# A change to a kernel

A Trainium2 kernel in Tile. Each change is traced through the code before it is run; then its result is given, and at the end why.

## The inputs

From the reference program:

~~~python
D_MODEL = 2048
BATCH = 1
SEQ = 256
DEPTH = 1
HEAD_DIM = 128
N_ATTN_HEADS = 8
ATTN_WIDTH = N_ATTN_HEADS * HEAD_DIM
CONV_CHANNELS = D_MODEL - ATTN_WIDTH
CONV_GROUPS = 8
MIX_WIDTH = ATTN_WIDTH + CONV_CHANNELS
IN_COLS = 3 * ATTN_WIDTH + 2 * CONV_CHANNELS
MOBA_BLOCK = 256
MOBA_TOPK = 3
Q_CHUNK = 64
CONV_WIDTH = 31
D_FF = 4 * D_MODEL
RMS_EPS = 1e-6
LN_EPS = 1e-5
DEPTH_2 = 2
GRID_W = 64
CTX_LEN = 256
HALF_DIM = HEAD_DIM // 2
AXIS_FREQS = HEAD_DIM // 4
ROPE_THETA = 10000.0
N_HEADS_A = 8
N_KV_A = 2
N_HEADS_B = 8
N_KV_B = 2
G_A = N_HEADS_A // N_KV_A
G_B = N_HEADS_B // N_KV_B
Q_BLOCK = 128
WINDOW = 128
BAND = Q_BLOCK + 2 * WINDOW
ATTN_SCALE = HEAD_DIM ** -0.5
NEG_INF = -1e30
Q_W = (N_HEADS_A + N_HEADS_B) * HEAD_DIM
KV_A_W = N_KV_A * HEAD_DIM
KV_B_W = N_KV_B * HEAD_DIM
KV_W = 2 * KV_A_W + 2 * KV_B_W
ATTN_WIDTH_2 = Q_W
EVEN_IN = Q_W + KV_W + ATTN_WIDTH_2
POOL_WIDTH = D_MODEL
POOL_SIZES = (2, 4, 8, 16)
N_POOL_GROUPS = len(POOL_SIZES)
EPS = 1e-6
def setup_inputs(seed=0):
    out = dict(first_inputs(seed))
    for name, value in second_inputs(seed + 1).items():
        if name != "x":
            out[name + "_2"] = value
    return out
def setup_inputs(seed=0):
    import zlib
    import numpy as np
    out = dict(_drawn_inputs(seed))
    spreads = {}
    factors = {'g_mix_pre': 2.945,
     'b_glu': 3.598,
     'ln_conv_g': 3.406,
     'ln_conv_b': 4.214,
     'g_mix_post': 3.649,
     'g_ffn_pre': 4.186,
     'g_ffn_post': 4.714,
     'ev_mod_b_2': 3.235,
     'ev_pre_g_2': 5.105,
     'ev_post_g_2': 22.478,
     'ev_q_norm_2': 8.0,
     'ev_k_norm_2': 8.0,
     'ev_sink_2': 8.0,
     'od_mod_b_2': 4.494,
     'od_pre_g_2': 4.745,
     'od_post_g_2': 23.053,
     'od_pool_scale_2': 3.255}
    for name, (base, spread) in spreads.items():
        noise = np.random.default_rng([zlib.crc32(name.encode()), seed]).standard_normal(out[name].shape)
        drawn = base * np.exp(spread * noise) if base else spread * noise
        out[name] = __import__('jax').numpy.asarray(drawn.astype(out[name].dtype))
    for name, factor in factors.items():
        out[name] = (out[name] * factor).astype(out[name].dtype)
    return out
~~~

## The kernel

This version passes the check below. Parts that the changes do not touch are left out, as marked.

~~~python
import math
from contextlib import ExitStack
import numpy as np
import concourse.bass as bass
import concourse.tile as tile
from concourse import mybir
from concourse._compat import with_exitstack
F32 = mybir.dt.float32
F32R = mybir.dt.float32r
BF16 = mybir.dt.bfloat16
AF = mybir.ActivationFunctionType
OP = mybir.AluOpType
AX = mybir.AxisListType
P = 128
S = 256
KT = 16
DH = 128
SCALE = DH ** -0.5
N_TAPS = 31
PAD = N_TAPS - 1
POOLS = (2, 4, 8, 16)
PCOLS = [
# ... lines 23 to 27 left out
POFF = {}
# ... lines 29 to 32 left out
PTOT = _o
class WUnit:
    def __init__(self, src, pe, post=None, side=None):
        self.src, self.pe, self.post, self.side = src, pe, post, side
class Call:
    def __init__(self, fn, flush=True):
        self.fn, self.flush = fn, flush
@with_exitstack
def tile_net(ctx: ExitStack, tc: tile.TileContext, xT, ctxT, prm, cst, cstb,
# ... lines 42 to 45 left out
    big = ctx.enter_context(tc.tile_pool(name="big", bufs=1))
    wraw = ctx.enter_context(tc.tile_pool(name="wraw", bufs=RAWB))
    wsp = ctx.enter_context(tc.tile_pool(name="wsp", bufs=HLB))
    tp = ctx.enter_context(tc.tile_pool(name="tp", bufs=4))
    sm = ctx.enter_context(tc.tile_pool(name="sm", bufs=2))
    psm = ctx.enter_context(tc.tile_pool(name="psm", bufs=4, space=bass.MemoryType.PSUM))
    pss = ctx.enter_context(tc.tile_pool(name="pss", bufs=2, space=bass.MemoryType.PSUM))
    pst = ctx.enter_context(tc.tile_pool(name="pst", bufs=1, space=bass.MemoryType.PSUM))
    psv = ctx.enter_context(tc.tile_pool(name="psv", bufs=1, space=bass.MemoryType.PSUM))
    drm = ctx.enter_context(tc.tile_pool(name="drm", bufs=1, space=bass.MemoryType.DRAM))
    ctx.enter_context(tc.manual_schedule())
    hT = big.tile([P, KT, S], F32, name="hT")
    G = big.tile([P, KT, S], F32, name="G")
    opA = (big.tile([P, KT, S], F32R, name="Ahi"), big.tile([P, KT, S], F32R, name="Alo"))
    opB = (big.tile([P, KT, S], F32R, name="Bhi"), big.tile([P, KT, S], F32R, name="Blo"))
    prmt = big.tile([P, PTOT], F32, name="prmt")
    cstt = big.tile([P, 128 + 512], F32, name="cstt")
    cstbt = big.tile([P, 128 + 1024], BF16, name="cstbt")
    ones = big.tile([P, P], F32, name="ones")
    eps6 = big.tile([P, 1], F32, name="eps6")
    eps5 = big.tile([P, 1], F32, name="eps5")
    def par(n, i=None, j=None):
        o, e = POFF[n]
        if i is None:
            return prmt[:, o:e]
        return prmt[:, o + i:o + (i + 1 if j is None else j)]
# ... lines 72 to 82 left out
    def bc2(t):
        return t[:, None, :].to_broadcast([P, 2, S])
    def tmp(name="t"):
        return tp.tile([P, 2, S], F32, tag="t", name=name)
    bg = []
    side = []
    st = {"credit": 0.0, "rate": 0.0}
    def pump(amount):
        st["credit"] = min(st["credit"] + amount, 4.0)
        while bg and st["credit"] > 0:
            c, f = bg.pop(0)
            st["credit"] -= c
            f()
    def flush_bg():
        while bg:
            bg.pop(0)[1]()
        st["credit"] = 0.0
    def add_side(gen, delay=0):
        side.append([delay, gen])
    def step_sides():
        for s in list(side):
            if s[0] > 0:
                s[0] -= 1
                continue
            try:
                s[0] = next(s[1]) or 0
            except StopIteration:
                side.remove(s)
    def drain_sides():
        while side:
            step_sides()
# ... lines 114 to 116 left out
    def load_to(n):
        while ptr["load"] <= min(n, len(units) - 1):
            i = ptr["load"]
            raws[i] = wraw.tile([P, 1024], F32, tag="raw", name="raw")
            nc.sync.dma_start(raws[i], units[i].src)
            ptr["load"] += 1
    def split_upto(n):
        while ptr["split"] <= min(n, len(units) - 1):
            i = ptr["split"]
            load_to(i)
            r = raws.pop(i)
            hi = wsp.tile([P, 1024], F32R, tag="hi", name="hi")
            lo = wsp.tile([P, 1024], F32R, tag="lo", name="lo")
            a.activation(hi, r, AF.Copy)
            v.tensor_sub(lo, r, hi)
            splits[i] = (hi, lo)
            ptr["split"] += 1
    def rstd_from(acc, name, n=2048.0):
        ps = pst.tile([P, S], F32, tag="st", name="ps_" + name)
        pe.matmul(ps, ones, acc[:, 0], start=True, stop=False)
        pe.matmul(ps, ones, acc[:, 1], start=False, stop=True)
        sd = sm.tile([P, S], F32, tag="sd", name="sd_" + name, bufs=1)
        a.activation(sd, ps, AF.Sqrt, scale=1.0 / n, bias=eps6)
        r = sm.tile([P, S], F32, tag="rstd", name="r_" + name)
        v.reciprocal(r, sd)
        return r
    def split_to(dst, idx, src):
        a.activation(dst[0][:, idx], src, AF.Copy)
        v.tensor_sub(dst[1][:, idx], src, dst[0][:, idx])
    def mm_half(ps, hi, lo, X, k0, first, last, n=8):
        for j in range(n):
            pe.matmul(ps, hi[:, j], X[0][:, k0 + j], start=first and j == 0, stop=False)
            pe.matmul(ps, hi[:, j], X[1][:, k0 + j], start=False, stop=False)
        for j in range(n):
            pe.matmul(ps, lo[:, j], X[0][:, k0 + j], start=False, stop=last and j == n - 1)
    def kn8(t):
        return t.rearrange("p (k n) -> p k n", k=8)
    def gemm_pairs(W, X, tiles, evac, h0=0, ramp=False):
        items = []
        i0 = 0
        if ramp:
            box = {}
            def part(q, h):
                def f(hi, lo):
                    if h == 0:
                        box[q] = psm.tile([P, 2, S], F32, tag="mm", name="mmr")
                    mm_half(box[q][:, 0], kn8(hi), kn8(lo), X, 8 * h, h == 0, h == 1)
                return f
            def fin(q):
                def f():
                    evac(q // 2, box[q][:, 0:1], q % 2)
                return f
            for h in range(2):
                for q in range(4):
                    items.append(WUnit(W[tiles[q], h0 + h], part(q, h), fin(q) if h else None))
            i0 = 2
        for i in range(i0, len(tiles) // 2):
            box2 = {}
            for q in range(2):
                for h in range(2):
                    def f(hi, lo, q=q, h=h, box2=box2):
                        if q == 0 and h == 0:
                            box2["ps"] = psm.tile([P, 2, S], F32, tag="mm", name="mm")
                        mm_half(box2["ps"][:, q], kn8(hi), kn8(lo), X, 8 * h, h == 0, h == 1)
                    def post(i=i, box2=box2):
                        evac(i, box2["ps"], None)
                    items.append(WUnit(W[tiles[2 * i + q], h0 + h], f,
                                       post if (q == 1 and h == 1) else None))
        return items
    def rng(i, q):
        return slice(2 * i, 2 * i + 2) if q is None else slice(2 * i + q, 2 * i + q + 1)
    items = []
    pools = {}
    def open_pool(name):
        def f():
            cm = tc.tile_pool(name=name, bufs=1)
            pools[name] = (cm, cm.__enter__())
        return Call(f, False)
    def close_pool(name):
        def f():
            pools[name][0].__exit__(None, None, None)
        return Call(f, False)
    def pool(name):
        return pools[name][1]
    z = {}
    def start():
# ... lines 203 to 208 left out
        for n, shp in (("V", [P, 2, 1024]), ("hp", [P, 8, PAD + S]), ("y", [P, 8, S])):
            z[n] = p1.tile(shp, F32, name=n)
        v.memset(z["hp"][:, :, 0:PAD], 0.0)
        z["hbg"] = sm.tile([P, 8], F32, tag="hbg", name="hbg", bufs=1)
# ... lines 213 to 219 left out
        acc = sm.tile([P, 2, S], F32, tag="acc", name="acc_x", bufs=1)
# ... lines 221 to 228 left out
    def x_stats():
        acc = z["acc_x"]
        z["rx"] = rstd_from(acc, "x")
        ps = pst.tile([P, 2], F32, tag="st", name="ps_xt")
        for t in range(2):
            for j in range(2):
                pe.matmul(ps[:, t:t + 1], acc[:, j, t * P:(t + 1) * P], ones[:, 0:1], start=j == 0, stop=j == 1)
        z["rxt"] = sm.tile([P, 2], F32, tag="rxt", name="rxt", bufs=1)
        a.activation(z["rxt"], ps, AF.Sqrt, scale=1.0 / 2048.0, bias=eps6)
        v.reciprocal(z["rxt"], z["rxt"])
    def conv_taps(c0):
        hp, y = z["hp"], z["y"]
        wo = POFF["w_dw"][0]
        def tap(c, j):
            def f():
                w = prmt[:, wo + c * N_TAPS + j:wo + c * N_TAPS + j + 1]
                if j == 0:
                    v.tensor_scalar(y[:, c], hp[:, c, 0:S], w, par("b_dw", c), op0=OP.mult, op1=OP.add)
                else:
                    v.scalar_tensor_tensor(y[:, c], hp[:, c, j:j + S], w, y[:, c], op0=OP.mult, op1=OP.add)
            return f
# ... lines 250 to 252 left out
    def u_evac(i, ps, q):
        t = tmp("ut")
        v.tensor_tensor(t, ps, bc2(z["rx"]), op=OP.mult)
        sg = tmp("us")
        a.activation(sg[:, 0], t[:, 1], AF.Tanh, scale=0.5, bias=z["hbg"][:, i:i + 1])
        a.activation(sg[:, 0], sg[:, 0], AF.Copy, scale=0.5, bias=0.5)
        v.scalar_tensor_tensor(z["hp"][:, i, PAD:], t[:, 0], par("b_glu", i), sg[:, 0], op0=OP.add, op1=OP.mult)
        if i % 2 == 1:
            conv_taps(i - 1)
    def v_units(blk):
        box = {}
        res = []
        for u in range(8):
            def f(hi, lo, u=u):
                if u == 0:
                    box["ps"] = [psm.tile([P, 512], F32, tag="mm", name="mmv") for _ in range(2)]
                h3, l3 = (t.rearrange("p (k n) -> p k n", k=2) for t in (hi, lo))
                for j in range(2):
                    k = 2 * u + j
                    for t in range(2):
                        sl = slice(t * P, (t + 1) * P)
                        ps = box["ps"][t]
                        pe.matmul(ps, opA[0][:, k, sl], h3[:, j], start=k == 0, stop=False)
                        pe.matmul(ps, opA[0][:, k, sl], l3[:, j], start=False, stop=False)
                        pe.matmul(ps, opA[1][:, k, sl], h3[:, j], start=False, stop=k == KT - 1)
            def post():
                for t in range(2):
                    a.activation(z["V"][:, t, blk * 512:(blk + 1) * 512], box["ps"][t], AF.Copy,
                                 scale=z["rxt"][:, t:t + 1])
                if blk == 1:
                    z["v1"] = True
            res.append(WUnit(w_v[blk, u], f, post if u == 7 else None))
        return res
    def attn1(h, q, k, hh):
        slope = 2.0 ** (-(h + 1))
        sc = pss.tile([P, 2, S], F32, tag="sc", name="sc")
# ... lines 289 to 292 left out
        m = sm.tile([P, 4], F32, tag="m", name="m", bufs=4)
# ... lines 294 to 304 left out
        pt = pst.tile([P, 3, P], F32, tag="st", name="pt")
# ... lines 306 to 313 left out
        V = z["V"]
        pv = psv.tile([P, S], F32, tag="pv", name="pv")
# ... lines 316 to 320 left out
    def qk_evac(i, ps, q):
        pr, isk = i // 2, i % 2
        t = pool("p1").tile([P, 2, S], F32, tag="k" if isk else "q", name="qk", bufs=2)
# ... lines 324 to 334 left out
    def ln_conv():
        y = z["y"]
        sq = z["hp"]
        def tree(src, acc):
            v.tensor_add(acc, src[:, 0:2], src[:, 2:4])
            v.tensor_add(acc, acc, src[:, 4:6])
            v.tensor_add(acc, acc, src[:, 6:8])
        def ssum(acc):
            ps = pst.tile([P, S], F32, tag="st", name="ps_ln")
            pe.matmul(ps, ones, acc[:, 0], start=True, stop=False)
            pe.matmul(ps, ones, acc[:, 1], start=False, stop=True)
            return ps
        acc = sm.tile([P, 2, S], F32, tag="acc", name="lna", bufs=1)
# ... lines 348 to 350 left out
        mu = sm.tile([P, S], F32, tag="sd", name="mu", bufs=1)
# ... lines 352 to 355 left out
        acc2 = sm.tile([P, 2, S], F32, tag="acc", name="lnb", bufs=1)
# ... lines 357 to 359 left out
        sd = sm.tile([P, S], F32, tag="sd", name="sdl", bufs=1)
        a.activation(sd, ps, AF.Sqrt, scale=1.0 / 1024.0, bias=eps5)
        r = sm.tile([P, S], F32, tag="rstd", name="rl")
# ... lines 363 to 375 left out
    def out_half_units(h):
        res = []
        for i in range(8):
            box = {}
            for q in range(2):
                def f(hi, lo, q=q, box=box):
                    if q == 0:
                        box["ps"] = psm.tile([P, 2, S], F32, tag="mm", name="mmo")
                    mm_half(box["ps"][:, q], kn8(hi), kn8(lo), opB, 8 * h, True, True)
                def post(i=i, box=box):
                    Gi = G[:, 2 * i:2 * i + 2]
                    if h == 0:
                        a.activation(Gi, box["ps"], AF.Copy)
                    else:
                        v.tensor_add(Gi, Gi, box["ps"])
                        post_sq(i, Gi, Gi, par("g_mix_post"))
                res.append(WUnit(w_out[2 * i + q, h], f, post if q == 1 else None))
        return res
    def post_sq(i, src, dst, g, q=None):
        if i == 0 and not q:
            z["acc"] = sm.tile([P, 2, S], F32, tag="acc", name="acc", bufs=1)
        if q is None:
            if i == 0:
                a.activation(z["acc"], src, AF.Square)
            else:
                t = tmp("sq")
                a.activation(t, src, AF.Square)
                v.tensor_add(z["acc"], z["acc"], t)
            for j in range(2):
                a.activation(dst[:, j], src[:, j], AF.Copy, scale=g[:, 2 * i + j:2 * i + j + 1])
        else:
            if i == 0:
                a.activation(z["acc"][:, q], src[:, 0], AF.Square)
            else:
                t = tmp("sq")
                a.activation(t[:, 0], src[:, 0], AF.Square)
                v.tensor_add(z["acc"][:, q], z["acc"][:, q], t[:, 0])
            a.activation(dst[:, 0], src[:, 0], AF.Copy, scale=g[:, 2 * i + q:2 * i + q + 1])
    def mix_post():
        r = rstd_from(z["acc"], "mix")
        g = par("g_ffn_pre")
        for j in range(8):
            sl = slice(2 * j, 2 * j + 2)
            t = tmp("mt")
            v.tensor_tensor(t, G[:, sl], bc2(r), op=OP.mult)
            v.tensor_add(hT[:, sl], hT[:, sl], t)
            for k in (2 * j, 2 * j + 1):
                a.activation(opA[0][:, k], hT[:, k], AF.Copy, scale=g[:, k:k + 1])
                v.scalar_tensor_tensor(opA[1][:, k], hT[:, k], g[:, k:k + 1], opA[0][:, k],
                                       op0=OP.mult, op1=OP.subtract)
            a.activation(G[:, sl], hT[:, sl], AF.Square)
    def h_stats():
        acc = sm.tile([P, 2, S], F32, tag="acc", name="acc_h", bufs=1)
        v.tensor_add(acc, G[:, 0:2], G[:, 2:4])
        for j in range(2, 8):
            v.tensor_add(acc, acc, G[:, 2 * j:2 * j + 2])
        z["rh"] = rstd_from(acc, "h")
    def rate(x):
        return Call(lambda: st.update(rate=x), False)
    items.append(open_pool("p1"))
    items.append(Call(start, False))
    items.append(rate(1.15))
    u_tiles = [t for i in range(8) for t in (i, 8 + i)]
    uu = gemm_pairs(w_in[16:32], opA, u_tiles, u_evac)
    items += uu[:2] + [Call(x_stats, False)] + uu[2:]
    items += v_units(0)
    qk_tiles = [t for i in range(4) for t in (2 * i, 2 * i + 1, 8 + 2 * i, 9 + 2 * i)]
    items += gemm_pairs(w_in[0:16], opA, qk_tiles, qk_evac)
    items += v_units(1)
    half0 = out_half_units(0)
    def start_ln():
        drain_sides()
        bg.append((1.0, lambda: add_side(ln_conv())))
    items.append(Call(start_ln))
    items += half0
    def end_ln():
        flush_bg()
        drain_sides()
    items.append(Call(end_ln))
    items += out_half_units(1)
    items.append(Call(mix_post))
    items.append(close_pool("p1"))
    mods = {}
    def silu_cols(name, dst):
        t = sm.tile([P, 16], F32, tag="sc16", name="sc16")
        a.activation(t, par(name), AF.Tanh, scale=0.5)
        v.scalar_tensor_tensor(dst, t, 1.0, par(name), op0=OP.add, op1=OP.mult)
        v.tensor_scalar(dst, dst, 0.5, None, op0=OP.mult)
    def mod_jobs(W, grp, who, pname, key, mbn, nbuf):
        hold = {}
        seq = [(b, k) for b in range(2) for k in range(KT)]
        def load(n):
            if n < len(seq):
                b, k = seq[n]
                t = pool(pname).tile([P, 1024], F32, tag="mraw", name="mraw", bufs=nbuf)
                o = grp * 2048 + b * 1024
                nc.gpsimd.dma_start(t, W[k * P:(k + 1) * P, o:o + 1024])
                hold[n] = t
        def unit(n):
            def f():
                b, k = seq[n]
                if n == 0:
                    for w in who:
                        mods[key, w, grp] = big.tile([P, 16], F32, name=f"mc_{key}_{w}_{grp}")
                    for q in range(nbuf):
                        load(q)
                t = hold.pop(n)
                for w in who:
                    if k == 0:
                        hold[w] = pool(pname).tile([P, 1024], F32, tag="macc" + w, name="macc")
                    ac = hold[w]
                    s = z["silu_" + w][:, k:k + 1]
                    if k == 0:
                        v.tensor_scalar(ac, t, s, None, op0=OP.mult)
                    else:
                        v.scalar_tensor_tensor(ac, t, s, ac, op0=OP.mult, op1=OP.add)
                load(n + nbuf)
                if k == KT - 1:
                    for w in who:
                        add_side(fin(w, b, hold[w]), 1)
            return f
        def fin(w, b, ac):
            ps = pst.tile([P, 512], F32, tag="st", name="ps_mod")
            for q in range(2):
                pe.matmul(ps[32 * q:32 * q + 32, :], ones[:, 0:32], ac[:, 512 * q:512 * q + 512],
                          start=True, stop=True)
            row = tp.tile([P, 512], F32, tag="t", name="mrow")
            a.activation(row[0:64], ps[0:64], AF.Copy)
            d = drm.tile([2, 512], F32, name=f"md_{key}_{w}_{grp}_{b}")
            nc.gpsimd.dma_start(d, row[0:64:32, :])
            col = mods[key, w, grp]
            nc.gpsimd.dma_start(col[:, 8 * b:8 * b + 8], d.rearrange("a (b p) -> p (a b)", p=P))
            if b == 1:
                yield 3
                v.tensor_add(col, col, par(mbn, 16 * grp, 16 * grp + 16))
            yield 0
        cost = 1.22 * len(who)
        for n in range(len(seq)):
            bg.append((cost, unit(n)))
    items.append(open_pool("pf"))
    def ffn_start():
        for n, w in (("c", "x"), ("cc", "c")):
            z["silu_" + w] = big.tile([P, 16], F32, name="silu_" + w)
            silu_cols(n, z["silu_" + w])
        mod_jobs(ev_mod, 0, "xc", "pf", "ev", "ev_mb", 3)
        mod_jobs(ev_mod, 1, "xc", "pf", "ev", "ev_mb", 3)
        mod_jobs(ev_mod, 2, "x", "pf", "ev", "ev_mb", 3)
        mod_jobs(od_mod, 0, "x", "pf", "od", "od_mb", 3)
    def ff1_evac(i, ps, q):
        sl = rng(i, q)
        n = 2 if q is None else 1
        y = tmp("fy")
        rb = z["rh"][:, None, :].to_broadcast([P, n, S])
        v.scalar_tensor_tensor(y[:, 0:n], ps, 0.0, rb, op0=OP.max, op1=OP.mult)
        s = tmp("fs")
        a.activation(s[:, 0:n], y[:, 0:n], AF.Square)
        a.activation(opB[0][:, sl], s[:, 0:n], AF.Copy)
        v.tensor_sub(opB[1][:, sl], s[:, 0:n], opB[0][:, sl])
    def ff2_evac(Q):
        def f(i, ps, q):
            Gi = G[:, 2 * i:2 * i + 2]
            if Q == 0:
                a.activation(Gi, ps, AF.Copy)
            else:
                v.tensor_add(Gi, Gi, ps)
                if Q == 3:
                    post_sq(i, Gi, Gi, par("g_ffn_post"))
        return f
    def ctx_prep():
        def ld(j):
            t = pool("pf").tile([P, 2, S], F32, tag="cx", name="cx", bufs=2)
            nc.sync.dma_start(t, ctxT[:, 2 * j:2 * j + 2])
            return t
        def sq(j):
            def f():
                t = ld(j)
                if j == 0:
                    z["acc_c"] = sm.tile([P, 2, S], F32, tag="acc", name="acc_c", bufs=1)
                    a.activation(z["acc_c"], t, AF.Square)
                else:
                    s = tmp("sqc")
                    a.activation(s, t, AF.Square)
                    v.tensor_add(z["acc_c"], z["acc_c"], s)
                if j == 7:
                    add_side(fin(), 2)
            return f
        def fin():
            z["rc"] = rstd_from(z["acc_c"], "c")
            yield 0
        def nrm(j):
            def f():
                t = ld(j)
                if j == 0:
                    drain_sides()
                    z["gsc"] = sm.tile([P, 16], F32, tag="gsc", name="gsc", bufs=1)
                    v.scalar_tensor_tensor(z["gsc"], mods["ev", "c", 1], 1.0, par("ev_pre"), op0=OP.add, op1=OP.mult)
                v.tensor_tensor(t, t, bc2(z["rc"]), op=OP.mult)
                mod_split(opA, j, t, z["gsc"], mods["ev", "c", 0])
            return f
        for j in range(8):
            bg.append((0.6, sq(j)))
        for j in range(4):
            bg.append((2.0, lambda: None))
        for j in range(8):
            bg.append((1.3, nrm(j)))
    def mod_split(dst, j, t, gs, sh):
        f = tmp("ms")
        for q in range(2):
            k = 2 * j + q
            a.activation(f[:, q], t[:, q], AF.Identity, scale=gs[:, k:k + 1], bias=sh[:, k:k + 1])
        split_to(dst, slice(2 * j, 2 * j + 2), f)
    items.append(Call(ffn_start))
    items.append(rate(1.05))
    for Q in range(4):
        f1 = gemm_pairs(w_ff1, opA, list(range(16 * Q, 16 * Q + 16)), ff1_evac, ramp=Q == 0)
        if Q == 0:
            f1 = f1[:4] + [Call(h_stats, False)] + f1[4:]
        items += f1
        f2 = gemm_pairs(w_ff2, opB, list(range(16)), ff2_evac(Q), h0=2 * Q)
        if Q == 3:
            items.append(Call(lambda: ctx_prep()))
        items += f2
    def rope(dst, src, n=2):
        cb = cosT[:, None, :].to_broadcast([P, n, S])
        t1 = tmp("rt1")
        v.tensor_tensor(t1[:, 0:n], src, cb, op=OP.mult)
        t2 = tmp("rt2")
        h = 64
        v.tensor_tensor(t2[0:h, 0:n], src[h:P], sinT[h:P, None, :].to_broadcast([h, n, S]), op=OP.mult)
        v.tensor_tensor(t2[h:P, 0:n], src[0:h], sinT[0:h, None, :].to_broadcast([h, n, S]), op=OP.mult)
        v.tensor_add(dst, t1[:, 0:n], t2[:, 0:n])
    def knorm(dst, ps):
        a.activation(dst, ps, AF.Copy)
        sq = pool("pe").tile([P, 2, S], F32, tag="sq1", name="ksq")
        a.activation(sq, ps, AF.Square)
        yield 0
        p2 = pst.tile([P, 2, S], F32, tag="st", name="ps_k")
        pe.matmul(p2.rearrange("p a b -> p (a b)"), ones, sq.rearrange("p a b -> p (a b)"), start=True, stop=True)
        a.activation(sq, p2, AF.Sqrt, scale=1.0 / DH, bias=eps6)
        v.reciprocal(sq, sq)
        v.scalar_tensor_tensor(dst, dst, par("kn"), sq, op0=OP.mult, op1=OP.mult)
    def kc_evac(i, ps, q):
        K = z["K"]
        if i == 0:
            add_side(knorm(K[:, 0:2, S:2 * S], ps), 0)
        else:
            a.activation(K[:, 2:4, S:2 * S], ps, AF.Copy)
    def kx_evac(i, ps, q):
        K = z["K"]
        if i == 0:
            def g():
                t = pool("pe").tile([P, 2, S], F32, tag="q", name="kn", bufs=2)
                for y in knorm(t, ps):
                    yield y
                rope(K[:, 0:2, 0:S], t)
            add_side(g(), 0)
        else:
            t = tmp("kb")
            a.activation(t, ps, AF.Copy)
            rope(K[:, 2:4, 0:S], t)
    def ffn_post_jobs():
        r = rstd_from(z["acc"], "ffn")
        acc = z["acc_e"] = sm.tile([P, 2, S], F32, tag="acc", name="acc_e", bufs=1)
        for j in range(8):
            resid(j, r, acc)
        z["re"] = rstd_from(acc, "e")
        gs = z["gsx"] = sm.tile([P, 16], F32, tag="gsx", name="gsx", bufs=1)
        v.scalar_tensor_tensor(gs, mods["ev", "x", 1], 1.0, par("ev_pre"), op0=OP.add, op1=OP.mult)
        fx = z["fx"] = sm.tile([P, 16], F32, tag="fx", name="fx", bufs=1)
        v.tensor_mul(fx, mods["ev", "x", 2], par("ev_post"))
    def resid(j, r, acc):
        sl = slice(2 * j, 2 * j + 2)
        t = tmp("rs")
        v.tensor_tensor(t, G[:, sl], bc2(r), op=OP.mult)
        v.tensor_add(hT[:, sl], hT[:, sl], t)
        if j == 0:
            a.activation(acc, hT[:, sl], AF.Square)
        else:
            s = tmp("rq")
            a.activation(s, hT[:, sl], AF.Square)
            v.tensor_add(acc, acc, s)
    def x_operand(j, r, gs, sh):
        sl = slice(2 * j, 2 * j + 2)
        t = tmp("xo")
        v.tensor_tensor(t, hT[:, sl], bc2(r), op=OP.mult)
        mod_split(opB, j, t, gs, sh)
    def ev_start():
        flush_bg()
        drain_sides()
        p2 = pool("pe")
        z["K"] = p2.tile([P, 4, 2 * S], F32, name="K")
        z["V2"] = p2.tile([P, 4, 512], F32, name="V2")
        z["tr"] = z["pv"] = 0
        z["sink8"] = sm.tile([P, 8], F32, tag="sink8", name="sink8", bufs=1)
        v.tensor_scalar(z["sink8"], par("sink"), 1.0 / SCALE, None, op0=OP.mult)
        ffn_post_jobs()
    def ev_operand():
        for j in range(8):
            x_operand(j, z["re"], z["gsx"], mods["ev", "x", 0])
    def v2_units():
        box = {}
        res = []
        for u in range(8):
            def f(hi, lo, u=u):
                if u == 0:
                    box["ps"] = [psm.tile([P, 512], F32, tag="mm", name="mmv") for _ in range(4)]
                h3, l3 = (t.rearrange("p (k n) -> p k n", k=2) for t in (hi, lo))
                for j in range(2):
                    k = 2 * u + j
                    for t in range(4):
                        X = opB if t < 2 else opA
                        sl = slice((t % 2) * P, (t % 2 + 1) * P)
                        ps = box["ps"][t]
                        pe.matmul(ps, X[0][:, k, sl], h3[:, j], start=k == 0, stop=False)
                        pe.matmul(ps, X[0][:, k, sl], l3[:, j], start=False, stop=False)
                        pe.matmul(ps, X[1][:, k, sl], h3[:, j], start=False, stop=k == KT - 1)
            def post():
                for t in range(4):
                    a.activation(z["V2"][:, t], box["ps"][t], AF.Copy)
            res.append(WUnit(ev_v[u], f, post if u == 7 else None))
        return res
    def q_evac(i):
        def f(_, ps, q):
            t = tmp("qr")
            rot = pool("pe").tile([P, 2, S], F32, tag="q", name="q", bufs=2)
            if i < 4:
                sq = pool("pe").tile([P, 2, S], F32, tag="sq1", name="qsq")
                a.activation(sq, ps, AF.Square)
                a.activation(t, ps, AF.Copy, scale=par("qn"))
                add_side(q_stats(i, sq, rot), 0)
            else:
                a.activation(t, ps, AF.Copy)
                for hh in range(2):
                    add_side(attn2(2 * i + hh, rot, hh, None), 1 + 3 * hh)
            rope(rot, t)
        return f
    def q_stats(i, sq, rot):
        ps = psv.tile([P, 4], F32, tag="pv", name="ps_q")
        for hh in range(2):
            for t in range(2):
                pe.matmul(ps[:, 2 * hh + t:2 * hh + t + 1], sq[:, hh, t * P:(t + 1) * P], ones[:, 0:1],
                          start=True, stop=True)
        rq = sm.tile([P, 4], F32, tag="rq", name="rq", bufs=3)
        a.activation(rq, ps, AF.Sqrt, scale=1.0 / DH, bias=eps6)
        v.reciprocal(rq, rq)
        v.tensor_scalar(rq, rq, SCALE, None, op0=OP.mult)
        for hh in range(2):
            add_side(attn2(2 * i + hh, rot, hh, rq[:, 2 * hh:2 * hh + 2]), 3 * hh)
        yield 0
    def z_evac(i):
        def f(_, ps, q):
            th = tmp("zt")
            a.activation(th, ps, AF.Tanh, scale=0.5)
            while z["pv"] < 2 * i - 2:
                step_sides()
            zz = G[:, 12 + 2 * (i % 2):14 + 2 * (i % 2)]
            v.scalar_tensor_tensor(zz, th, 1.0, ps, op0=OP.add, op1=OP.mult)
            z["zz", i] = zz
        return f
    def attn2(h, qt, hh, rq):
        isB = h >= 8
        kv = h // 4
        K, V = z["K"], z["V2"]
        while z["tr"] < h - 1:
            yield 0
        m = sm.tile([P, 6], F32, tag="m2", name="m2", bufs=4)
        scs = []
        for t in range(2):
            sc = pss.tile([P, 2 * S], F32, tag="sc", name="sc2")
            scs.append(sc)
            pe.matmul(sc, qt[:, hh, t * P:(t + 1) * P], K[:, kv], start=True, stop=not isB)
            if isB:
                pe.matmul(sc[:, 0:S], identb, wmask[:, t], start=False, stop=True)
            v.tensor_reduce(m[:, t:t + 1], sc, axis=AX.X, op=OP.max)
        if isB:
            v.tensor_scalar(m[:, 0:2], m[:, 0:2], z["sink8"][:, h - 8:h - 7], -SCALE, op0=OP.max, op1=OP.mult)
# ... lines 752 to 756 left out
        for t in range(2):
            a.activation(p[:, t], scs[t], AF.Exp, scale=SCALE if isB else rq[:, t:t + 1],
                         bias=m[:, t:t + 1], accum_out=m[:, 2 + t:3 + t])
        yield 0
# ... lines 761 to 770 left out
        for t in range(2):
            pt = pst.tile([P, 4, P], F32, tag="st", name="pt2")
# ... lines 773 to 781 left out
        pv = psv.tile([P, S], F32, tag="pv", name="pv2")
        for c in range(4):
            pe.matmul(pv, V[:, c, kv * P:(kv + 1) * P], pT[:, c], start=c == 0, stop=c == 3)
        z["pv"] = h + 1
        y = tmp("y")
        v.tensor_mul(y[:, 0], pv, z["zz", h // 2][:, h % 2])
        split_to(opA, h, y[:, 0])
    def res_evac(gname):
        def f(i, ps, q):
            post_sq(i, ps, G[:, rng(i, q)], z[gname], q)
        return f
    items.append(Call(lambda: (flush_bg(), drain_sides())))
    items.append(close_pool("pf"))
    items.append(open_pool("pe"))
    items.append(Call(ev_start))
    items.append(rate(0.0))
    kc = gemm_pairs(ev_in[16:20], opA, [0, 1, 2, 3], kc_evac)
    items += kc[:4] + [Call(ev_operand, False)] + kc[4:]
    def ev_mods():
        mod_jobs(od_mod, 1, "x", "pe", "od", "od_mb", 2)
        mod_jobs(od_mod, 2, "x", "pe", "od", "od_mb", 2)
    items.append(Call(ev_mods))
    items.append(rate(0.75))
    items += gemm_pairs(ev_in[16:20], opB, [0, 1, 2, 3], kx_evac)
    items += v2_units()
    def qz(kind, i):
        base = 2 * i + (0 if kind == "q" else 20)
        return gemm_pairs(ev_in, opB, [base, base + 1], (q_evac if kind == "q" else z_evac)(i))
    items += qz("q", 0)
    for i in range(8):
        if i < 7:
            items += qz("q", i + 1)
        items += qz("z", i)
    evo = gemm_pairs(ev_out, opA, list(range(16)), res_evac("fx"), ramp=True)
    items += evo[:4] + [Call(drain_sides)] + evo[4:]
    def od_start():
        flush_bg()
        drain_sides()
        r = rstd_from(z["acc"], "evo")
        acc = sm.tile([P, 2, S], F32, tag="acc", name="acc_o", bufs=1)
        for j in range(8):
            resid(j, r, acc)
        ro = rstd_from(acc, "o")
        gs = sm.tile([P, 16], F32, tag="gsx", name="gso", bufs=1)
        v.scalar_tensor_tensor(gs, mods["od", "x", 1], 1.0, par("od_pre"), op0=OP.add, op1=OP.mult)
        for j in range(8):
            x_operand(j, ro, gs, mods["od", "x", 0])
        fx = z["fo"] = sm.tile([P, 16], F32, tag="fx", name="fo", bufs=1)
        v.tensor_mul(fx, mods["od", "x", 2], par("od_post"))
        z["hps"] = sm.tile([P, 16], F32, tag="hps", name="hps", bufs=1)
        v.tensor_scalar(z["hps"], par("pool_scale"), 0.5, None, op0=OP.mult)
    W_U = 8 + S + 8
    def od_bufs():
        p3 = pool("po")
        z["up"] = [p3.tile([P, 4, W_U], F32, name=f"up{i}") for i in range(1)]
        z["s1"] = [p3.tile([P, 4, W_U], F32, name=f"s1{i}") for i in range(2)]
        for t in z["up"]:
            v.memset(t[:, :, 0:8], 0.0)
            v.memset(t[:, :, 8 + S:], 0.0)
        z["cnt"] = p3.tile([P, 4, S], F32, name="cnt")
        nc.gpsimd.dma_start(z["cnt"], cnt)
    def u3_evac(g):
        def f(i, ps, q):
            up = z["up"][0]
            n0 = 2 * i if q is None else 2 * i + q
            n = 2 if q is None else 1
            a.activation(up[:, n0:n0 + n, 8:8 + S], ps, AF.Copy)
            if (q is None and i == 1) or (i == 1 and q == 1):
                windows(g)
        return f
    def windows(g):
        up = z["up"][0]
        w = POOLS[g]
        A, B = z["s1"]
        L = 8 + S + 8
        v.tensor_add(A[:, :, 1:L], up[:, :, 0:L - 1], up[:, :, 1:L])
        cur, other = A, B
        lo, hi, sz = 1, L, 2
        while sz < w:
            d = sz // 2
            v.tensor_add(other[:, :, lo + d:hi - d], cur[:, :, lo:hi - 2 * d], cur[:, :, lo + 2 * d:hi])
            lo, hi = lo + d, hi - d
            cur, other = other, cur
            sz *= 2
        cb = z["cnt"][:, g:g + 1].to_broadcast([P, 4, S])
        v.tensor_tensor(other[:, :, 8:8 + S], cur[:, :, 8:8 + S], cb, op=OP.mult)
        v.tensor_sub(cur[:, :, 8:8 + S], other[:, :, 8:8 + S], up[:, :, 8:8 + S])
        ph = pool("po").tile([P, 4, S], F32R, tag="ph", name="ph")
        pl = pool("po").tile([P, 4, S], F32R, tag="pl", name="pl")
        a.activation(ph, cur[:, :, 8:8 + S], AF.Copy)
        v.tensor_sub(pl, cur[:, :, 8:8 + S], ph)
        z["pool"] = (ph, pl)
    def g3_evac(g):
        def f(i, ps, q):
            th = tmp("gt")
            a.activation(th, ps, AF.Tanh, scale=0.5)
            zz = pool("po").tile([P, 2, S], F32, tag="gz", name="gz", bufs=2)
            v.scalar_tensor_tensor(zz, th, 1.0, ps, op0=OP.add, op1=OP.mult)
            z["gz", g, i] = zz
        return f
    def pool_units(g):
        res = []
        for i in range(2):
            box = {}
            def f(hi, lo, box=box):
                h4, l4 = (t.rearrange("p (n k m) -> p n k m", n=2, k=4) for t in (hi, lo))
                ps = box["ps"] = psm.tile([P, 2, S], F32, tag="mm", name="mmp")
                for q in range(2):
                    mm_half(ps[:, q], h4[:, q], l4[:, q], z["pool"], 0, True, True, n=4)
            def post(i=i, box=box):
                ps = box["ps"]
                y = tmp("py")
                for q in range(2):
                    n = 4 * g + 2 * i + q
                    v.scalar_tensor_tensor(y[:, q], ps[:, q], z["hps"][:, n:n + 1], z["gz", g, i][:, q],
                                           op0=OP.mult, op1=OP.mult)
                split_to(opA, slice(4 * g + 2 * i, 4 * g + 2 * i + 2), y)
            res.append(WUnit(od_pool[g, i], f, post))
        return res
    items.append(Call(od_start))
    items.append(close_pool("pe"))
    items.append(open_pool("po"))
    items.append(Call(od_bufs))
    for g in range(4):
        items += gemm_pairs(od_in, opB, list(range(4 * g, 4 * g + 4)), u3_evac(g), ramp=g == 0)
        items += gemm_pairs(od_in, opB, list(range(16 + 4 * g, 20 + 4 * g)), g3_evac(g))
        items += pool_units(g)
    items += gemm_pairs(od_out, opA, list(range(16)), res_evac("fo"), ramp=True)
    def final():
        r = rstd_from(z["acc"], "fin")
        for j in range(8):
            sl = slice(2 * j, 2 * j + 2)
            t = tmp("fo")
            v.tensor_tensor(t, G[:, sl], bc2(r), op=OP.mult)
            v.tensor_add(hT[:, sl], hT[:, sl], t)
            nc.sync.dma_start(out[:, sl], hT[:, sl])
    items.append(Call(final))
    items.append(close_pool("po"))
    units.extend(it for it in items if isinstance(it, WUnit))
    deferred = []
    def run_deferred():
        while deferred:
            deferred.pop(0)()
    n = 0
    for it in items:
        if isinstance(it, Call):
            if it.flush:
                run_deferred()
# ... lines 930 to 938 left out
        step_sides()
        pump(st["rate"])
        n += 1
    run_deferred()
def _feat(t):
    return np.ascontiguousarray(t.reshape(S, KT, P).transpose(2, 1, 0))
def _stat(w, k=8):
    K, N = w.shape
    return np.ascontiguousarray(
        w.reshape(K // (k * P), k, P, N // P, P).transpose(3, 0, 2, 1, 4)).reshape(N // P, K // (k * P), P, k * P)
def _mov(w):
    K, N = w.shape
    return np.ascontiguousarray(
        w.reshape(8, 2, P, N // 512, 512).transpose(3, 0, 2, 1, 4)).reshape(N // 512, 8, P, 1024)
def _cols(t):
    return t.reshape(-1, P).T
def _constants():
    import ml_dtypes
    pos = np.arange(S)
    inv = np.float32(10000.0) ** (-np.arange(32, dtype=np.float32) / np.float32(32))
    ang = np.concatenate([(pos // 64).astype(np.float32)[:, None] * inv,
                          (pos % 64).astype(np.float32)[:, None] * inv], axis=-1).astype(np.float32)
    cos, sin = np.cos(ang).T, np.sin(ang).T
    cst = np.concatenate([np.eye(P), np.concatenate([cos, cos]), np.concatenate([sin, -sin])], axis=1)
    q = np.arange(S).reshape(2, P)[:, :, None]
    k = np.arange(S)[None, None, :]
    nd = np.where(k <= q, -(q - k), -1e30).transpose(1, 0, 2).reshape(P, 2 * S)
    wm = np.where(np.abs(k - q) <= 128, 0.0, -1e30).transpose(1, 0, 2).reshape(P, 2 * S)
    cstb = np.concatenate([np.eye(P), nd, wm], axis=1)
    t = np.arange(S)
    cnt = np.stack([1.0 / (np.clip(t + w // 2, 0, S) - np.clip(t - w // 2, 0, S)) for w in POOLS])
    cnt = np.broadcast_to(cnt.astype(np.float32)[None], (P, 4, S))
    return (np.ascontiguousarray(cst.astype(np.float32)), np.ascontiguousarray(cstb.astype(ml_dtypes.bfloat16)),
            np.ascontiguousarray(cnt))
def kernel(**inputs):
    import concourse.bacc as _bacc
    from concourse.bass_utils import run_bass_kernel_spmd as _run
    w = {k: np.asarray(t) for k, t in inputs.items()}
    f = {
        "g_mix_pre": _cols(w["g_mix_pre"]), "b_glu": _cols(w["b_glu"]), "b_dw": _cols(w["b_dw"]),
        "ln_g": _cols(w["ln_conv_g"]), "ln_b": _cols(w["ln_conv_b"]), "g_mix_post": _cols(w["g_mix_post"]),
        "g_ffn_pre": _cols(w["g_ffn_pre"]), "g_ffn_post": _cols(w["g_ffn_post"]),
        "ev_pre": _cols(w["ev_pre_g_2"]), "ev_post": _cols(w["ev_post_g_2"]),
        "ev_mb": _cols(w["ev_mod_b_2"]), "od_mb": _cols(w["od_mod_b_2"]),
        "od_pre": _cols(w["od_pre_g_2"]), "od_post": _cols(w["od_post_g_2"]),
        "pool_scale": _cols(w["od_pool_scale_2"]), "c": _cols(w["c_2"]), "cc": _cols(w["c_ctx_2"]),
        "qn": _cols(w["ev_q_norm_2"]), "kn": _cols(w["ev_k_norm_2"]),
        "sink": np.broadcast_to(w["ev_sink_2"].reshape(1, 8), (P, 8)),
        "w_dw": w["w_dw"].reshape(N_TAPS, 8, P).transpose(2, 1, 0).reshape(P, 8 * N_TAPS),
    }
    prm = np.ascontiguousarray(np.concatenate([f[n] for n, _ in PCOLS], axis=1))
    cst, cstb, cnt = _constants()
    wi = w["w_in"][0]
    ei = w["ev_w_in_2"][0]
    ekq = np.concatenate([ei[:, 0:2304], ei[:, 2560:2816], ei[:, 3072:]], axis=1)
    ev = np.concatenate([ei[:, 2304:2560], ei[:, 2816:3072]], axis=1)
    pw = w["od_pool_w_2"][0]
    pw = np.ascontiguousarray(pw.reshape(4, 4, P, 2, 2, P).transpose(0, 3, 2, 4, 1, 5)).reshape(4, 2, P, 1024)
    arrays = {
        "xT": _feat(w["x"][0]), "ctxT": _feat(w["ctx_2"][0]), "prm": prm, "cst": cst, "cstb": cstb,
        "w_in": _stat(np.concatenate([wi[:, 0:2048], wi[:, 3072:]], axis=1)), "w_v": _mov(wi[:, 2048:3072]),
        "w_out": _stat(w["w_out"][0]), "w_ff1": _stat(w["w_ff1"][0]), "w_ff2": _stat(w["w_ff2"][0]),
        "ev_mod": np.ascontiguousarray(w["ev_mod_w_2"][0]), "ev_in": _stat(ekq), "ev_v": _mov(ev)[0],
        "ev_out": _stat(w["ev_w_out_2"][0]), "od_mod": np.ascontiguousarray(w["od_mod_w_2"][0]),
        "od_in": _stat(w["od_w_in_2"][0]), "od_pool": pw, "od_out": _stat(w["od_w_out_2"][0]), "cnt": cnt,
    }
    nc = _bacc.Bacc("TRN2", target_bir_lowering=False, num_devices=1)
    args = [nc.dram_tensor(f"in_{n}", t.shape, mybir.dt.from_np(t.dtype), kind="ExternalInput").ap()
            for n, t in arrays.items()]
    args.append(nc.dram_tensor("out_y", (P, KT, S), F32, kind="ExternalOutput").ap())
    with tile.TileContext(nc) as tc:
        tile_net(tc, *args)
    r = _run(nc, [{f"in_{n}": t for n, t in arrays.items()}], core_ids=[0])
    y = np.asarray(r.results[0]["out_y"])
    return np.ascontiguousarray(y.transpose(2, 1, 0)).reshape(1, S, KT * P)
~~~

## The check

Each version is built for the chip and then run in the instruction-level simulator with its race detector on. The run must end, and the outputs must be finite and agree with the reference within bounds. A version can fail by a data race, a semaphore race, a deadlock, NaN or inf, wrong values, a read of memory that it has not written, or a refusal by the build. The simulator fills memory that was never written with NaN and refuses most reads of bytes that still belong to an earlier tile. Tile gives a tile its slot at its first write; tiles of one tag take their slots in the order in which the code first writes them, while other ready work may be reordered; a deadlock over slots is found when the kernel is built. The race detector takes semaphore waits and drains, with what follows from them, as order. Queue order serves between TensorE's matmuls and transposes, except in the row-tile case below; on another engine it does not order a compute instruction's write after an earlier compute instruction's read, whatever the distance. It also counts as data races, when nothing orders them, two engines on one PSUM bank and 32-partition quadrant, reads included; two matmuls from different row tiles of one tiling mode into one bank and quadrant; and two Pool instructions in which different Q7 cores both read or both write the same 16 partitions, the cores being counted from each operand's start partition. A wait on an engine's compute instruction covers its earlier compute instructions. Most reads of SBUF or PSUM bytes last written under another tensor's name are refused, padding included.

## Change 1, to the kernel above

~~~diff
--- before.py
+++ after.py
@@ -462,7 +462,7 @@
         v.scalar_tensor_tensor(dst, t, 1.0, par(name), op0=OP.add, op1=OP.mult)
         v.tensor_scalar(dst, dst, 0.5, None, op0=OP.mult)
     def mod_jobs(W, grp, who, pname, key, mbn, nbuf):
-        hold = {}
+        hold, jobs = {}, []
         seq = [(b, k) for b in range(2) for k in range(KT)]
         def load(n):
             if n < len(seq):
@@ -482,7 +482,7 @@
                 t = hold.pop(n)
                 for w in who:
                     if k == 0:
-                        hold[w] = pool(pname).tile([P, 1024], F32, tag="macc" + w, name="macc")
+                        hold[w] = pool(pname).tile([P, 1024], F32, tag="macc" + w, name="macc", bufs=2)
                     ac = hold[w]
                     s = z["silu_" + w][:, k:k + 1]
                     if k == 0:
@@ -492,7 +492,7 @@
                 load(n + nbuf)
                 if k == KT - 1:
                     for w in who:
-                        add_side(fin(w, b, hold[w]), 1)
+                        add_side(fin(w, b, hold[w]), 6)
             return f
         def fin(w, b, ac):
             ps = pst.tile([P, 512], F32, tag="st", name="ps_mod")
@@ -511,16 +511,15 @@
             yield 0
         cost = 1.22 * len(who)
         for n in range(len(seq)):
-            bg.append((cost, unit(n)))
+            jobs.append((cost, unit(n)))
+        return jobs
     items.append(open_pool("pf"))
     def ffn_start():
         for n, w in (("c", "x"), ("cc", "c")):
             z["silu_" + w] = big.tile([P, 16], F32, name="silu_" + w)
             silu_cols(n, z["silu_" + w])
-        mod_jobs(ev_mod, 0, "xc", "pf", "ev", "ev_mb", 3)
-        mod_jobs(ev_mod, 1, "xc", "pf", "ev", "ev_mb", 3)
-        mod_jobs(ev_mod, 2, "x", "pf", "ev", "ev_mb", 3)
-        mod_jobs(od_mod, 0, "x", "pf", "od", "od_mb", 3)
+        for g, w in ((0, "xc"), (1, "xc"), (2, "x")):
+            bg.extend(mod_jobs(ev_mod, g, w, "pf", "ev", "ev_mb", 3))
     def ff1_evac(i, ps, q):
         sl = rng(i, q)
         n = 2 if q is None else 1
@@ -533,13 +532,13 @@
         v.tensor_sub(opB[1][:, sl], s[:, 0:n], opB[0][:, sl])
     def ff2_evac(Q):
         def f(i, ps, q):
-            Gi = G[:, 2 * i:2 * i + 2]
+            Gi = G[:, rng(i, q)]
             if Q == 0:
                 a.activation(Gi, ps, AF.Copy)
             else:
                 v.tensor_add(Gi, Gi, ps)
                 if Q == 3:
-                    post_sq(i, Gi, Gi, par("g_ffn_post"))
+                    post_sq(i, Gi, Gi, par("g_ffn_post"), q)
         return f
     def ctx_prep():
         def ld(j):
@@ -550,7 +549,7 @@
             def f():
                 t = ld(j)
                 if j == 0:
-                    z["acc_c"] = sm.tile([P, 2, S], F32, tag="acc", name="acc_c", bufs=1)
+                    z["acc_c"] = pool("pf").tile([P, 2, S], F32, tag="acc_c", name="acc_c")
                     a.activation(z["acc_c"], t, AF.Square)
                 else:
                     s = tmp("sqc")
@@ -585,13 +584,13 @@
             a.activation(f[:, q], t[:, q], AF.Identity, scale=gs[:, k:k + 1], bias=sh[:, k:k + 1])
         split_to(dst, slice(2 * j, 2 * j + 2), f)
     items.append(Call(ffn_start))
-    items.append(rate(1.05))
+    items.append(rate(0.85))
     for Q in range(4):
         f1 = gemm_pairs(w_ff1, opA, list(range(16 * Q, 16 * Q + 16)), ff1_evac, ramp=Q == 0)
         if Q == 0:
             f1 = f1[:4] + [Call(h_stats, False)] + f1[4:]
         items += f1
-        f2 = gemm_pairs(w_ff2, opB, list(range(16)), ff2_evac(Q), h0=2 * Q)
+        f2 = gemm_pairs(w_ff2, opB, list(range(16)), ff2_evac(Q), h0=2 * Q, ramp=True)
         if Q == 3:
             items.append(Call(lambda: ctx_prep()))
         items += f2
@@ -606,7 +605,7 @@
         v.tensor_add(dst, t1[:, 0:n], t2[:, 0:n])
     def knorm(dst, ps):
         a.activation(dst, ps, AF.Copy)
-        sq = pool("pe").tile([P, 2, S], F32, tag="sq1", name="ksq")
+        sq = pool("pe").tile([P, 2, S], F32, tag="q", name="ksq", bufs=2)
         a.activation(sq, ps, AF.Square)
         yield 0
         p2 = pst.tile([P, 2, S], F32, tag="st", name="ps_k")
@@ -699,7 +698,7 @@
             t = tmp("qr")
             rot = pool("pe").tile([P, 2, S], F32, tag="q", name="q", bufs=2)
             if i < 4:
-                sq = pool("pe").tile([P, 2, S], F32, tag="sq1", name="qsq")
+                sq = tmp("qsq")
                 a.activation(sq, ps, AF.Square)
                 a.activation(t, ps, AF.Copy, scale=par("qn"))
                 add_side(q_stats(i, sq, rot), 0)
@@ -798,10 +797,10 @@
     kc = gemm_pairs(ev_in[16:20], opA, [0, 1, 2, 3], kc_evac)
     items += kc[:4] + [Call(ev_operand, False)] + kc[4:]
     def ev_mods():
-        mod_jobs(od_mod, 1, "x", "pe", "od", "od_mb", 2)
-        mod_jobs(od_mod, 2, "x", "pe", "od", "od_mb", 2)
+        for g in range(2):
+            bg.extend(mod_jobs(od_mod, g, "x", "pe", "od", "od_mb", 2))
     items.append(Call(ev_mods))
-    items.append(rate(0.75))
+    items.append(rate(0.8))
     items += gemm_pairs(ev_in[16:20], opB, [0, 1, 2, 3], kx_evac)
     items += v2_units()
     def qz(kind, i):
@@ -826,20 +825,20 @@
         v.scalar_tensor_tensor(gs, mods["od", "x", 1], 1.0, par("od_pre"), op0=OP.add, op1=OP.mult)
         for j in range(8):
             x_operand(j, ro, gs, mods["od", "x", 0])
-        fx = z["fo"] = sm.tile([P, 16], F32, tag="fx", name="fo", bufs=1)
-        v.tensor_mul(fx, mods["od", "x", 2], par("od_post"))
         z["hps"] = sm.tile([P, 16], F32, tag="hps", name="hps", bufs=1)
         v.tensor_scalar(z["hps"], par("pool_scale"), 0.5, None, op0=OP.mult)
     W_U = 8 + S + 8
     def od_bufs():
         p3 = pool("po")
         z["up"] = [p3.tile([P, 4, W_U], F32, name=f"up{i}") for i in range(1)]
-        z["s1"] = [p3.tile([P, 4, W_U], F32, name=f"s1{i}") for i in range(2)]
+        Gf = G.rearrange("p a b -> p (a b)")
+        z["s1"] = [Gf[:, i * 4 * W_U:(i + 1) * 4 * W_U].rearrange("p (a b) -> p a b", a=4) for i in range(2)]
         for t in z["up"]:
             v.memset(t[:, :, 0:8], 0.0)
             v.memset(t[:, :, 8 + S:], 0.0)
-        z["cnt"] = p3.tile([P, 4, S], F32, name="cnt")
+        z["cnt"] = p3.tile([P, 4, 16], F32, name="cnt")
         nc.gpsimd.dma_start(z["cnt"], cnt)
+        bg.extend(mod_jobs(od_mod, 2, "x", "po", "od", "od_mb", 2))
     def u3_evac(g):
         def f(i, ps, q):
             up = z["up"][0]
@@ -863,9 +862,13 @@
             lo, hi = lo + d, hi - d
             cur, other = other, cur
             sz *= 2
-        cb = z["cnt"][:, g:g + 1].to_broadcast([P, 4, S])
-        v.tensor_tensor(other[:, :, 8:8 + S], cur[:, :, 8:8 + S], cb, op=OP.mult)
-        v.tensor_sub(cur[:, :, 8:8 + S], other[:, :, 8:8 + S], up[:, :, 8:8 + S])
+        v.scalar_tensor_tensor(other[:, :, 8:8 + S], cur[:, :, 8:8 + S], 1.0 / w, up[:, :, 8:8 + S],
+                               op0=OP.mult, op1=OP.subtract)
+        for e, c0 in ((0, 8), (1, S)):
+            cb = z["cnt"][:, g:g + 1, 8 * e:8 * e + 8].to_broadcast([P, 4, 8])
+            v.tensor_tensor(other[:, :, c0:c0 + 8], cur[:, :, c0:c0 + 8], cb, op=OP.mult)
+            v.tensor_sub(other[:, :, c0:c0 + 8], other[:, :, c0:c0 + 8], up[:, :, c0:c0 + 8])
+        cur = other
         ph = pool("po").tile([P, 4, S], F32R, tag="ph", name="ph")
         pl = pool("po").tile([P, 4, S], F32R, tag="pl", name="pl")
         a.activation(ph, cur[:, :, 8:8 + S], AF.Copy)
@@ -902,11 +905,18 @@
     items.append(close_pool("pe"))
     items.append(open_pool("po"))
     items.append(Call(od_bufs))
+    items.append(rate(0.7))
     for g in range(4):
         items += gemm_pairs(od_in, opB, list(range(4 * g, 4 * g + 4)), u3_evac(g), ramp=g == 0)
         items += gemm_pairs(od_in, opB, list(range(16 + 4 * g, 20 + 4 * g)), g3_evac(g))
         items += pool_units(g)
-    items += gemm_pairs(od_out, opA, list(range(16)), res_evac("fo"), ramp=True)
+    def od_gate():
+        flush_bg()
+        drain_sides()
+        fx = z["fo"] = sm.tile([P, 16], F32, tag="fx", name="fo", bufs=1)
+        v.tensor_mul(fx, mods["od", "x", 2], par("od_post"))
+    oo = gemm_pairs(od_out, opA, list(range(16)), res_evac("fo"), ramp=True)
+    items += oo[:2] + [Call(od_gate, False)] + oo[2:]
     def final():
         r = rstd_from(z["acc"], "fin")
         for j in range(8):
@@ -967,7 +977,8 @@
     cstb = np.concatenate([np.eye(P), nd, wm], axis=1)
     t = np.arange(S)
     cnt = np.stack([1.0 / (np.clip(t + w // 2, 0, S) - np.clip(t - w // 2, 0, S)) for w in POOLS])
-    cnt = np.broadcast_to(cnt.astype(np.float32)[None], (P, 4, S))
+    cnt = np.concatenate([cnt[:, :8], cnt[:, -8:]], axis=1)
+    cnt = np.broadcast_to(cnt.astype(np.float32)[None], (P, 4, 16))
     return (np.ascontiguousarray(cst.astype(np.float32)), np.ascontiguousarray(cstb.astype(ml_dtypes.bfloat16)),
             np.ascontiguousarray(cnt))
 def kernel(**inputs):
~~~

### Trace

1. The hunks in order.
   - `mod_jobs`: returns a `jobs` list; tags `maccx`/`maccc` go to two slots; the `fin` delay goes from 1 to 6.
   - `ffn_start`: queues ev groups 0, 1, 2 only; od group 0 leaves.
   - `ff2_evac`: `G[:, rng(i, q)]`, and `q` is passed to `post_sq`.
   - `ctx_prep`: `acc_c` moves from `sm` tag `acc` to pool `pf`.
   - FFN rate 0.85; every `w_ff2` GEMM uses `ramp=True` (psm tag `mm`).
   - `knorm`: `ksq` goes to tag `q` (two slots). `q_evac`: `qsq` goes to tp tag `t` (four slots).
   - `ev_mods`: od groups 0 and 1, rate 0.8.
   - `od_start` loses `fo`; `od_bufs` puts `s1` in `G`, makes `cnt` [P,4,16] and queues od group 2 in `po`.
   - `windows`: scale by `1.0 / w`, with two edge corrections.
   - `od_gate` after two units of `oo`; host `cnt` becomes 16 columns.

2. `macc`. Job n = 0 creates slot A (b = 0), n = 15 queues `fin` at delay 6, and n = 16 takes slot B. Slot A is wanted again at the next group's n = 0, sixteen jobs after the first `fin` was queued. Could `fin` still be unemitted then? At cost 1.22 and rate 0.85, sixteen jobs need about 19.5 credit, less at most 4 saved, so about 18 items, each with a `step_sides()`. Six steps have passed by then. The `xc` groups cost 2.44 and are slower.

3. `flush_bg` steps no sides, so a large remainder would be dangerous. FFN cost: 64 × 2.44 + 32 × 1.22 = 195.2, plus ctx 4.8 + 8 + 10.4 = 23.2, total 218.4. Units: 4 × (32 + 32) = 256, giving 217.6, and the credit saved before the phase adds up to 4. Only a tail of `nrm` jobs could remain, and those take no `macc`. In `pe`: 64 × 1.22 = 78.1 against (8 + 8 + 64 + 32) × 0.8 = 89.6, so the queue is empty before `od_start`. In `po` there is one group: two `macc` tiles in two slots, so even a flush of all 32 jobs never wants a third.

4. Who writes each gate before its use? `nrm(0)` calls `drain_sides()` before reading `mods["ev", "c", 1]`; the mod jobs precede it in `bg`. `mods["od", "x", 0]` and group 1 are queued in `ev_mods`; `od_start` runs `flush_bg()` and `drain_sides()` before reading them. `mods["od", "x", 2]` is read only in `od_gate`, after the same two calls. `z["fo"]` is first used by `res_evac("fo")`, whose earliest evacuation follows ramp unit 5; `od_gate` stands after unit 2. Each `unit` and `load` fetches `pool(pname)` only when run: `pe` is open until after `od_start`, and `po` is open from before `od_bufs`.

5. `ff2` ramp. Units 1 to 4 open `box[0..3]`, h = 0; units 5 to 8 close them. `fin(q)` passes `box[q][:, 0:1]`, [P,1,S]; `rng(0, 1)` is 1:2, also [P,1,S]. For Q = 3, (i, q) = (0, 0) makes `z["acc"]`, since `not q` holds; (0, 1) fills `acc[:, 1]`; i = 1 adds by halves; i = 2 to 7 take the whole-pair branch. Column `2 * i + q` of `g` is right. Does the first pair use `q is None` with i = 0? No, because `i0 = 2`. Both halves of `acc` are written before any add.

6. The same ramp holds four psm tiles at once. Does unit 4 wait for a slot whose evacuation is emitted later? The previous GEMM's last tile was opened before unit 1, and its `post` goes through `deferred`; the lines that emit it (930 to 938) are left out. The ramp from `qz("z", 7)` into `evo` makes the same demand in a passing version, over the same queue, and three more units stand between. For pair i = 2, one slot is needed after unit 8; `fin(0)` follows unit 5. Operand order also holds: h = 0 reads `opB` 0 to 7, and 8 to 15 are first read at unit 5, later than the old second unit.

7. `acc_c`. `sq(0)` writes it, jobs 1 to 7 add, and `rstd_from` reads it before `pf` closes, because `flush_bg(), drain_sides()` precedes `close_pool("pf")`. It no longer competes with `z["acc"]` in a one-slot tag.

8. `ksq` in tag `q`. First writes in order: kc `ksq` (#1), `kn` (#2), kx `ksq` (#3), then `rot` 0 (#4) and `rot` 1 (#5). #3 needs #1's last read, emitted when the kc side ended. #4 needs one of #2 and #3; `v2_units` gives eight items between, and `knorm` yields once. Nothing in the tag waits on an instruction that follows it.

9. `qsq` in tag `t`. First writes in `q_evac`: `sq`, `t`, `rt1`, `rt2`, which are four tiles in four slots; `t`, `rt1` and `rt2` end inside `rope`. `sq` ends at the matmuls in `q_stats`, one `step_sides()` later. May an earlier side in the list, `attn2`'s `y` or a `mrow`, be first written in between? Yes: `y` comes from sides appended sooner. It then takes the slot of a finished tile, three being released, since slots are drawn from a free pool rather than tied to `sq`'s turn. In `z_evac`, `th` is held through `step_sides()`; with one `y` that is two live tiles. The suspicion of a slot cycle closes on that allocation, though a strict rotation would reopen it.

10. Windows in `G`. `s1` covers flat columns 0 to 2175 of 4096. Are live values there? `od_start`'s `resid` reads `G` last, before `od_bufs`; `zz` ended in the ev part. The next other writer is `res_evac("fo")`, after `windows(3)`. The tensor stays `G`, so names and dependencies follow it. For w = 16, d = 1, 2, 4 moves lo 1 to 8 and hi 272 to 265, covering 8 to 263.

11. Values. `other = cur / w - up` on 8 to 263, then columns 8 to 15 and 256 to 263 are recomputed from an untouched `cur`. Truncation for w = 16 reaches t < 8 and t > 248, inside both edges. Host `cnt` concatenates the first and last 8, matching slices `8 * e`. `cur = other` then feeds `ph` and `pl`. The DMA shapes agree at [P,4,16]. VectorE reads SBUF only, and all operands start at partition 0.

12. Space. `po` totals 4352 + 256 + 8192 + 4096 + 8192 + 8192 = 33280 bytes. `pe` grows by 4096 for `macc` and loses 2048 for `sq1`. `pf` reaches 12288 + 16384 + 4096 + 2048 = 34816, still below `pe`'s printed 16384 + 4096 + 8192 + 8192 = 36864. The sum with RAWB and HLB cannot be formed; growth at the peak is 2 KiB.

13. PSUM and engines. `fin` still uses the single `st` tile, writing two column tiles (32-partition quadrants 0 and 1) from the full row range, so the row tile is the same. The PSUM page of the Trainium skill says collisions are per bank and quadrant, and Tile serializes two engines on one bank of a tile. No new Pool compute was added.

14. Weighing: no certain fault was found. The riskiest new access is `qsq`, held in the four-slot tag across a side step; it is closed by `add_side(q_stats(i, sq, rot), 0)` with three slots released by `rope(rot, t)`. A slot deadlock there or a tight SBUF total is the remaining doubt; the forecast is a pass.

Verdict before the run: it passes the check (chance of passing: 80 in 100).

### Result

The version passed the check.

## Why change 1 passed

A near version deadlocked:

~~~text
DeadlockException: Deadlock detected!
Tile cx_11847 (needed by I-11848, InstDMACopy from kernel.py::546) is waiting for a slot of tag 'cx' (without tag= or offset=, a tile's tag is its name) of pool 'pf' (bufs=2); all of that tag's slots are held by cx_11804, cx_11842.
Tile acc_11801 (needed by I-11802, InstActivation from kernel.py::408) is waiting for a slot of tag 'acc' (without tag= or offset=, a tile's tag is its name) of pool 'sm' (bufs=1); all of that tag's slots are held by acc_c_11656.
If the tiles on a line above must be live at the same time, raise bufs= for their tag or give some of them another tag.
  line 1019, in kernel: with tile.TileContext(nc) as tc:
~~~

From that version to this one:

~~~diff
--- before.py
+++ after.py
@@ -483,5 +483,5 @@
                 for w in who:
                     if k == 0:
-                        hold[w] = pool(pname).tile([P, 1024], F32, tag="macc" + w, name="macc", bufs=2 if pname == "pf" else 1)
+                        hold[w] = pool(pname).tile([P, 1024], F32, tag="macc" + w, name="macc", bufs=2)
                     ac = hold[w]
                     s = z["silu_" + w][:, k:k + 1]
@@ -550,5 +550,5 @@
                 t = ld(j)
                 if j == 0:
-                    z["acc_c"] = sm.tile([P, 2, S], F32, tag="acc", name="acc_c", bufs=1)
+                    z["acc_c"] = pool("pf").tile([P, 2, S], F32, tag="acc_c", name="acc_c")
                     a.activation(z["acc_c"], t, AF.Square)
                 else:
@@ -606,5 +606,5 @@
     def knorm(dst, ps):
         a.activation(dst, ps, AF.Copy)
-        sq = pool("pe").tile([P, 2, S], F32, tag="sq1", name="ksq")
+        sq = pool("pe").tile([P, 2, S], F32, tag="q", name="ksq", bufs=2)
         a.activation(sq, ps, AF.Square)
         yield 0
@@ -699,5 +699,5 @@
             rot = pool("pe").tile([P, 2, S], F32, tag="q", name="q", bufs=2)
             if i < 4:
-                sq = pool("pe").tile([P, 2, S], F32, tag="sq1", name="qsq")
+                sq = tmp("qsq")
                 a.activation(sq, ps, AF.Square)
                 a.activation(t, ps, AF.Copy, scale=par("qn"))
@@ -832,5 +832,6 @@
         p3 = pool("po")
         z["up"] = [p3.tile([P, 4, W_U], F32, name=f"up{i}") for i in range(1)]
-        z["s1"] = [p3.tile([P, 4, W_U], F32, name=f"s1{i}") for i in range(2)]
+        Gf = G.rearrange("p a b -> p (a b)")
+        z["s1"] = [Gf[:, i * 4 * W_U:(i + 1) * 4 * W_U].rearrange("p (a b) -> p a b", a=4) for i in range(2)]
         for t in z["up"]:
             v.memset(t[:, :, 0:8], 0.0)
~~~

The riskiest spot was `acc_c` meeting `z["acc"]`. Mod jobs cost 195.2; when the last `w_ff2` GEMM begins, 224 units at 0.85 have paid 190.4, at most 194.4 with saved credit. So the eight `sq` jobs run inside that GEMM, whose ramp emits `fin(0)`, hence `post_sq` with `i == 0`, after its fifth unit.

In the near version both accumulators used `sm` tag `acc`, `bufs=1`. The message shows it: `acc_11801`, first written by the Square I-11802, waits on `acc_c_11656`, while `cx_11847` finds both `cx` slots held. Likely, ScalarE's emitted order under `manual_schedule()` put the later `cx` squares behind I-11802; those squares must finish before `acc_c` is released, so the cycle closes.

Now `pool("pf").tile([P, 2, S], F32, tag="acc_c", name="acc_c")` gives `acc_c` its own slot and `z["acc"]` never waits for it. The rule comes from the message: tiles live together need slots enough or another tag.

In the kernel before the change, rate 1.05 had paid 235.2 against 234.24 of mod jobs by that point, so the squares ran at the GEMM's start; that pacing likely protected the shared tag.

On a chip. No chip run of this version is shown, and a pass in the simulator leaves that open.

The trace in hindsight. Step 7 decided it: "no longer competes with `z["acc"]` in a one-slot tag" names the protecting line, though it did not work out the interleaving and step 14 ranked `qsq` as riskier.

Step 10 is loose in "covering 8 to 263": the last add writes `lo + d:hi - d` = 8:265, columns 8 to 264; the 8 to 263 needed are still covered.

Step 6 leaned on the left-out deferred lines, and step 9 on a view of slot release that it did not prove. The pass settles the doubts over slots and SBUF total for the build.

To carry over. When background work paced by a credit rate is slowed or an evacuation is moved, recount which accumulators of a one-slot tag can be live at once, and check that neither the holder's remaining reads and writes nor the work they depend on is emitted behind the waiter on the same engine.
